# A change to a kernel

A Trainium2 kernel in Tile. Each change is traced through the code before it is run; then its result is given, and at the end why.

## The inputs

From the reference program:

~~~python
D_MODEL = 1024
BATCH = 1
SEQ = 512
DEPTH = 2
EPS = 1e-6
D_FF = 2816
Q_BLOCK = 128
NUM_BUCKETS = 32
MAX_DISTANCE = 1024
ROPE_THETA = 10000.0
NEG_BIG = -1e30
DIFF_HEADS = 4
DIFF_QK_DIM = 32
DIFF_V_DIM = 64
DIL_HEADS = 6
DIL_HEAD_DIM = 64
DIL_PATTERNS = ((128, 1), (512, 4), (2048, 16))
MLA_HEADS = 6
MLA_Q_RANK = 256
MLA_KV_RANK = 128
MLA_NOPE_DIM = 64
MLA_ROPE_DIM = 32
MLA_V_DIM = 64
DIFF_WIDTH = DIFF_HEADS * DIFF_V_DIM
DIL_WIDTH = DIL_HEADS * DIL_HEAD_DIM
MLA_WIDTH = MLA_HEADS * MLA_V_DIM
MIX_WIDTH = DIFF_WIDTH + DIL_WIDTH + MLA_WIDTH
BIAS_HEADS = DIFF_HEADS + DIL_HEADS
IN_SIZES = (DIFF_HEADS * 2 * DIFF_QK_DIM, DIFF_HEADS * 2 * DIFF_QK_DIM, DIFF_WIDTH,
            DIL_WIDTH, DIL_WIDTH, DIL_WIDTH,
            MLA_Q_RANK, MLA_KV_RANK + MLA_ROPE_DIM)
IN_WIDTH = sum(IN_SIZES)
kernel_name = 'hybrid_parallel_diff_dilated_mla_encoder'
_drawn_inputs = setup_inputs
def setup_inputs(seed: int = 0) -> dict:
    key = jax.random.key(seed)
    keys = iter(jax.random.split(key, 32))
    L = DEPTH
    def w(shape, fan_in):
        return jax.random.normal(next(keys), shape, jnp.float32) * fan_in ** -0.5
    def g(shape):
        return 1.0 + 0.05 * jax.random.normal(next(keys), shape, jnp.float32)
    return {
        'x': jax.random.normal(next(keys), (BATCH, SEQ, D_MODEL), jnp.float32),
        'rel_bias': 0.5 * jax.random.normal(next(keys), (NUM_BUCKETS, BIAS_HEADS), jnp.float32),
        'ffn1_norm': g((L, D_MODEL)),
        'ffn1_wg': w((L, D_MODEL, D_FF), D_MODEL),
        'ffn1_wu': w((L, D_MODEL, D_FF), D_MODEL),
        'ffn1_wd': w((L, D_FF, D_MODEL), D_FF),
        'mix_norm': g((L, D_MODEL)),
        'w_in': w((L, D_MODEL, IN_WIDTH), D_MODEL),
        'diff_q_norm': g((L, DIFF_QK_DIM)),
        'diff_k_norm': g((L, DIFF_QK_DIM)),
        'diff_lambda': 0.1 * jax.random.normal(next(keys), (L, 4, DIFF_QK_DIM), jnp.float32),
        'diff_subln': g((L, DIFF_V_DIM)),
        'dil_q_norm': g((L, DIL_HEAD_DIM)),
        'dil_k_norm': g((L, DIL_HEAD_DIM)),
        'mla_q_norm': g((L, MLA_Q_RANK)),
        'mla_q_up': w((L, MLA_Q_RANK, MLA_HEADS * (MLA_NOPE_DIM + MLA_ROPE_DIM)), MLA_Q_RANK),
        'mla_kv_norm': g((L, MLA_KV_RANK)),
        'mla_kv_up': w((L, MLA_KV_RANK, MLA_HEADS * (MLA_NOPE_DIM + MLA_V_DIM)), MLA_KV_RANK),
        'mla_qn': g((L, MLA_NOPE_DIM + MLA_ROPE_DIM)),
        'mla_kn': g((L, MLA_NOPE_DIM + MLA_ROPE_DIM)),
        'w_o': w((L, MIX_WIDTH, D_MODEL), MIX_WIDTH),
        'ffn2_norm': g((L, D_MODEL)),
        'ffn2_wg': w((L, D_MODEL, D_FF), D_MODEL),
        'ffn2_wu': w((L, D_MODEL, D_FF), D_MODEL),
        'ffn2_wd': w((L, D_FF, D_MODEL), D_FF),
    }
def setup_inputs(seed=0):
    import zlib
    import numpy as np
    out = dict(_drawn_inputs(seed))
    spreads = {}
    factors = {'diff_q_norm': 2.886,
     'dil_q_norm': 8.0,
     'dil_k_norm': 8.0,
     'mla_q_norm': 8.0,
     'mla_kv_norm': 7.051,
     'mla_qn': 8.0,
     'mla_kn': 8.0}
    for name, (base, spread) in spreads.items():
        noise = np.random.default_rng([zlib.crc32(name.encode()), seed]).standard_normal(out[name].shape)
        drawn = base * np.exp(spread * noise) if base else spread * noise
        out[name] = __import__('jax').numpy.asarray(drawn.astype(out[name].dtype))
    for name, factor in factors.items():
        out[name] = (out[name] * factor).astype(out[name].dtype)
    return out
~~~

## The kernel

This version passes the check below. Parts that the changes do not touch are left out, as marked.

~~~python
import math
from contextlib import ExitStack
import numpy as np
import concourse.bass as bass
import concourse.tile as tile
from concourse import mybir
from concourse.masks import make_identity
from concourse._compat import with_exitstack
F32 = mybir.dt.float32
F32R = mybir.dt.float32r
AF = mybir.ActivationFunctionType
ALU = mybir.AluOpType
AX = mybir.AxisListType
PSUM = bass.MemoryType.PSUM
DRAM = bass.MemoryType.DRAM
P = 128
D = 1024
S = 512
L = 2
FF = 2816
KD = D // P
NT = S // P
EPS = 1e-6
BIG = 3.0e38
DIFF_H, DIL_H, MLA_H = 4, 6, 6
HEADS = DIFF_H + DIL_H
C_DQ, C_DV, C_LQ, C_LV, C_MQ = 0, 512, 768, 1536, 1920
LAG_T, LAG_AV, PREP = 2, 3, 1
FF_GROUPS = (2, 4, 4, 4, 4, 4)
@with_exitstack
def encoder_kernel(ctx: ExitStack, tc, T: dict, out):
    nc = tc.nc
    cp = ctx.enter_context(tc.tile_pool(name="cp", bufs=1))
    sb = ctx.enter_context(tc.tile_pool(name="sb", bufs=1))
    ps = ctx.enter_context(tc.tile_pool(name="ps", bufs=2, space=PSUM))
    dr = ctx.enter_context(tc.tile_pool(name="dr", bufs=1, space=DRAM))
    uid = [0]
    def nm(s):
        uid[0] += 1
        return f"{s}_{uid[0]}"
    def bank(tag):
        return ps.tile([P, 512], F32, tag=tag, bufs=PS_BUFS[tag], name=nm("ps" + tag))
    def t2k(tag, bufs, dt=F32, shape=(P, 512)):
        return sb.tile(list(shape), dt, tag=tag, bufs=bufs, name=nm(tag))
    def small(tag, shape, bufs=3):
        return sb.tile(list(shape), F32, tag=tag, bufs=bufs, name=nm(tag))
    PS_BUFS = {"A": 2, "B": 2, "C": 1, "D": 2, "E": 1}
    N_XG, N_A, N_PT, N_RAW, N_W, N_QK = 16, 6, 2, 2, 4, 8
    def split(hi, lo, src, scale=None):
        if scale is None:
            nc.scalar.activation(hi, src, AF.Copy)
            nc.vector.tensor_tensor(out=lo, in0=src, in1=hi.bitcast(F32), op=ALU.subtract)
        else:
            nc.scalar.activation(hi, src, AF.Copy, scale=scale)
            nc.vector.scalar_tensor_tensor(
                out=lo, in0=src, scalar=scale, in1=hi.bitcast(F32), op0=ALU.mult, op1=ALU.subtract
            )
    def mm3(o, a, b):
        n = len(a)
        for i in range(n):
            (ah, al), (bh, bl) = a[i], b[i]
            nc.tensor.matmul(o, ah, bh, start=(i == 0), stop=False)
            nc.tensor.matmul(o, ah, bl, start=False, stop=False)
            nc.tensor.matmul(o, al, bh, start=False, stop=(i == n - 1))
    ident = cp.tile([P, P], F32, name="ident")
    make_identity(nc, ident)
    ones = cp.tile([P, P], F32, name="ones")
    nc.vector.memset(ones, 1.0)
    nhalf = cp.tile([P, 64], F32, name="nhalf")
    nc.gpsimd.memset(nhalf, -0.5)
    def rstd(dst, ssq, n, cols):
        nc.vector.tensor_scalar(dst, ssq, 1.0 / n, EPS, op0=ALU.mult, op1=ALU.add)
        nc.gpsimd.tensor_tensor(out=dst, in0=dst, in1=nhalf[:, :cols], op=ALU.pow)
    xtok = []
    for t in range(NT):
        xt_ = sb.tile([P, D], F32, tag="whi", bufs=N_W, name=nm("xtok"))
        nc.sync.dma_start(xt_, T["x"][0, t * P:(t + 1) * P, :])
        xtok.append(xt_)
    grow = sb.tile([P, P], F32, tag="zn", bufs=3, name="grow")
    nc.vector.memset(grow, 1.0)
    G_COL = {}
    r0 = 0
    for name in ("ffn1_norm", "mix_norm", "ffn2_norm", "mla_q_norm", "mla_kv_norm"):
        n = T[name].shape[1] // P
        nc.scalar.dma_start(grow[r0:r0 + L * n, :], T[name].rearrange("l (k p) -> (l k) p", p=P))
        G_COL[name] = (r0, n)
        r0 += L * n
    for name, rep, w in (("diff_q_norm", 3, 32), ("diff_k_norm", 3, 32), ("dil_q_norm", 2, 64),
                         ("dil_k_norm", 2, 64), ("mla_qn", 1, 64), ("mla_kn", 1, 64)):
        for j in range(rep):
            nc.scalar.dma_start(grow[r0:r0 + L, j * w:(j + 1) * w], T[name][:, 0:w])
        G_COL[name] = (r0, 1)
        r0 += L
    gT = cp.tile([P, P], F32, name="gT")
    pg = bank("D")
    nc.tensor.transpose(pg[:, :P], grow, ident)
    nc.vector.tensor_copy(gT, pg[:, :P])
    def gcol(name, l, k=0):
        a, n = G_COL[name]
        c = a + l * n + k
        return gT[:, c:c + 1]
    for name, sc in (("diff_q_norm", 32 ** -0.5), ("dil_q_norm", 64 ** -0.5), ("mla_qn", 96 ** -0.5)):
        a, _ = G_COL[name]
        nc.vector.tensor_scalar(gT[:, a:a + L], gT[:, a:a + L], sc, None, op0=ALU.mult)
    xT = [cp.tile([P, S], F32, name=f"xT{k}") for k in range(KD)]
    for k in range(KD):
        px = bank("ABCD"[k % 4])
        for t in range(NT):
            nc.tensor.transpose(px[:, t * P:(t + 1) * P], xtok[t][:, k * P:(k + 1) * P], ident)
        nc.vector.tensor_copy(xT[k], px)
    def norm_operand(name, l):
        xg, sq = [], None
        for k in range(KD):
            h = t2k("xg", N_XG, F32R)
            lo = t2k("xg", N_XG, F32R)
            split(h, lo, xT[k], gcol(name, l, k))
            xg.append((h, lo))
            s_ = t2k("qk", N_QK)
            nc.scalar.activation(s_, xT[k], AF.Square)
            if k == 0:
                sq = t2k("o", 3)
                nc.gpsimd.tensor_copy(sq, s_)
            else:
                nc.gpsimd.tensor_tensor(out=sq, in0=sq, in1=s_, op=ALU.add)
        pst = bank("C")
        for t in range(NT):
            nc.tensor.matmul(pst[:, t:t + 1], sq[:, t * P:(t + 1) * P], ones[:, 0:1], start=True, stop=True)
        r = small("r", [P, NT], 2)
        rstd(r, pst[:, 0:NT], D, NT)
        return xg, r
    def row_bcast(r):
        dg = t2k("qk", N_QK)
        for t in range(NT):
            nc.vector.tensor_scalar(dg[:, t * P:(t + 1) * P], ident, r[:, t:t + 1], None, op0=ALU.mult)
        pb = bank("E")
        nc.tensor.matmul(pb, ones, dg, start=True, stop=True)
        rb = t2k("o", 3)
        nc.vector.tensor_copy(rb, pb)
        return rb
    def wload(src, shape):
        raw = sb.tile(list(shape), F32, tag="raw", bufs=N_RAW, name=nm("raw"))
        nc.sync.dma_start(raw, src)
        return raw
    def wsplit(src, shape):
        h = sb.tile(list(shape), F32R, tag="whi", bufs=N_W, name=nm("whi"))
        lo = sb.tile(list(shape), F32R, tag="wlo", bufs=N_W, name=nm("wlo"))
        split(h, lo, src)
        return h, lo
    def ffn(l, pre, last):
        xg, r = norm_operand(pre + "_norm", l)
        rb = row_bcast(r)
        wg = T[pre + "_wg"][l].rearrange("(k p) c -> p k c", p=P)
        wu = T[pre + "_wu"][l].rearrange("(k p) c -> p k c", p=P)
        wd = T[pre + "_wd"][l].rearrange("(j p) c -> p j c", p=P)
        def gate_up(m, raws, aT):
            i = m % 2
            c = slice(i * P, (i + 1) * P)
            rg, ru = raws
            gh, gl = wsplit(rg[:, :, c], [P, KD, P])
            pG = bank("A")
            mm3(pG, [(gh[:, k, :], gl[:, k, :]) for k in range(KD)], xg)
            uh, ul = wsplit(ru[:, :, c], [P, KD, P])
            pU = bank("B")
            mm3(pU, [(uh[:, k, :], ul[:, k, :]) for k in range(KD)], xg)
            tg = t2k("qk", N_QK)
            nc.vector.tensor_tensor(out=tg, in0=pG, in1=rb, op=ALU.mult)
            sg = t2k("qk", N_QK)
            nc.scalar.activation(sg, tg, AF.Silu)
            tu = t2k("qk", N_QK)
            nc.vector.tensor_tensor(out=tu, in0=pU, in1=rb, op=ALU.mult)
            nc.vector.tensor_tensor(out=tu, in0=tu, in1=sg, op=ALU.mult)
            ah = t2k("a", N_A, F32R)
            al = t2k("a", N_A, F32R) if len(aT) < 2 else t2k("pt", N_PT, F32R)
            split(ah, al, tu)
            aT.append((ah, al))
        def down(m0, gn, aT, final):
            for dp in range(KD // 2):
                rw = wload(wd[:, m0:m0 + gn, 2 * dp * P:2 * (dp + 1) * P], [P, gn, 2 * P])
                for i in range(2):
                    d = 2 * dp + i
                    dh, dl = wsplit(rw[:, :, i * P:(i + 1) * P], [P, gn, P])
                    pY = bank("D")
                    mm3(pY, [(dh[:, j, :], dl[:, j, :]) for j in range(gn)], aT)
                    nc.vector.scalar_tensor_tensor(
                        out=xT[d], in0=pY, scalar=0.5, in1=xT[d], op0=ALU.mult, op1=ALU.add
                    )
                    if final and last:
                        store_out(d)
        m0, pending = 0, None
        for gn in FF_GROUPS:
            aT = []
            for m in range(m0, m0 + gn):
                if m % 2 == 0:
                    cols = slice(m * P, (m + 2) * P)
                    raws = (wload(wg[:, :, cols], [P, KD, 2 * P]), wload(wu[:, :, cols], [P, KD, 2 * P]))
                gate_up(m, raws, aT)
                if m % 2 == 1 and pending is not None:
                    down(*pending, False)
                    pending = None
            pending = (m0, gn, aT)
            m0 += gn
        down(*pending, True)
    def store_out(d):
        po = bank("ABCE"[d % 4])
        for t in range(NT):
            nc.tensor.transpose(po[:, t * P:(t + 1) * P], xT[d][:, t * P:(t + 1) * P], ident)
        o = t2k("qk", N_QK)
        nc.vector.tensor_copy(o, po)
        nc.scalar.dma_start(
            out[0, :, d * P:(d + 1) * P].rearrange("(t p) c -> p t c", p=P),
            o.rearrange("p (t c) -> p t c", t=NT),
        )
    drep, ropeC, ropeS = [], {}, {}
    nlam = cp.tile([P, L], F32, name="nlam")
    subg = cp.tile([P, L, 64], F32, name="subg")
    def setup():
        rb33 = cp.tile([33, HEADS], F32, name="rb33")
        nc.vector.memset(rb33, 0.0)
        nc.vector.memset(rb33[32:33, DIFF_H:HEADS], 1.0)
        nc.scalar.dma_start(rb33[0:32, :], T["rel_bias"])
        oh = sb.tile([33, 1024], F32, tag="zl", bufs=1, name="oh")
        nc.scalar.dma_start(oh, T["c_onehot"])
        vec = sb.tile([HEADS, 1024], F32, tag="zq", bufs=1, name="vec")
        for j in range(2):
            pv = bank("C")
            nc.tensor.matmul(pv[:HEADS, :], rb33, oh[:, j * 512:(j + 1) * 512], start=True, stop=True)
            nc.vector.tensor_copy(vec[:, j * 512:(j + 1) * 512], pv[:HEADS, :])
        dvec = dr.tile([HEADS, 1024], F32, name="dvec")
        nc.scalar.dma_start(dvec, vec)
        drep.extend(dr.tile([P, 1024], F32, name=f"drep{h}") for h in range(HEADS))
        for h in range(HEADS):
            nc.scalar.dma_start(drep[h], dvec[h:h + 1, :].to_broadcast([P, 1024]))
        lamb = sb.tile([P, L, 4, 32], F32, tag="zn", bufs=3, name="lamb")
        nc.scalar.dma_start(lamb, T["diff_lambda"][None, :, :, :].to_broadcast([P, L, 4, 32]))
        lpr = sb.tile([P, L, 2, 32], F32, tag="zn", bufs=3, name="lpr")
        nc.vector.tensor_tensor(out=lpr, in0=lamb[:, :, 0::2, :], in1=lamb[:, :, 1::2, :], op=ALU.mult)
        ldot = cp.tile([P, L, 2], F32, name="ldot")
        nc.vector.tensor_reduce(out=ldot, in_=lpr, axis=AX.X, op=ALU.add)
        lexp = cp.tile([P, L, 2], F32, name="lexp")
        nc.scalar.activation(lexp, ldot, AF.Exp)
        nc.vector.tensor_tensor(out=nlam, in0=lexp[:, :, 1], in1=lexp[:, :, 0], op=ALU.subtract)
        nc.scalar.dma_start(subg, T["diff_subln"][None, :, :].to_broadcast([P, L, 64]))
        for l in range(L):
            li = 0.8 - 0.6 * math.exp(-0.3 * (l + 1))
            nc.vector.tensor_scalar(nlam[:, l:l + 1], nlam[:, l:l + 1], -li, None, op0=ALU.add)
            nc.vector.tensor_scalar(subg[:, l, :], subg[:, l, :], 1.0 - li, None, op0=ALU.mult)
        cs = sb.tile([P, NT, 2, 16], F32, tag="zn", bufs=3, name="cs")
        nc.scalar.dma_start(cs, T["c_rope"].rearrange("(t p) a c -> p t a c", p=P))
        for nme in ("mla_qn", "mla_kn"):
            gr = sb.tile([P, L, 32], F32, tag="zn", bufs=3, name=nm("gr"))
            nc.scalar.dma_start(gr, T[nme][None, :, 64:96].to_broadcast([P, L, 32]))
            for l in range(L):
                c_ = cp.tile([P, NT, 2, 16], F32, name=nm("rc"))
                s_ = cp.tile([P, NT, 2, 16], F32, name=nm("rs"))
                for a in range(2):
                    g_ = gr[:, l, None, a * 16:(a + 1) * 16].to_broadcast([P, NT, 16])
                    nc.vector.tensor_tensor(out=c_[:, :, a, :], in0=cs[:, :, 0, :], in1=g_, op=ALU.mult)
                    g_ = gr[:, l, None, (1 - a) * 16:(2 - a) * 16].to_broadcast([P, NT, 16])
                    nc.vector.tensor_tensor(out=s_[:, :, a, :], in0=cs[:, :, 1, :], in1=g_, op=ALU.mult)
                nc.vector.tensor_scalar(s_[:, :, 0, :], s_[:, :, 0, :], -1.0, None, op0=ALU.mult)
                ropeC[nme, l], ropeS[nme, l] = c_, s_
    def toeplitz(h):
        b = sb.tile([P, 896], F32, tag="toe", bufs=2, name=nm("toe"))
        nc.scalar.dma_start(b, bass.AP(drep[h].tensor, drep[h].offset + 127, [[1023, P], [1, 896]]))
        return b
    def mixer(l):
        xg, r = norm_operand("mix_norm", l)
        win = T["w_in"][l].rearrange("(k p) c -> p k c", p=P)
        def project(c0, n, dst):
            wl_ = []
            def load():
                raw = wload(win[:, :, c0:c0 + n], [P, KD, n])
                for hh in range(2):
                    h, lo = wsplit(raw[:, hh * 4:(hh + 1) * 4, :], [P, 4, n])
                    wl_.extend((h[:, k, :], lo[:, k, :]) for k in range(4))
            def piece(t):
                if t == 0:
                    load()
                pp = bank("A")
                tk = slice(t * P, (t + 1) * P)
                mm3(pp[:, :n], [(a[:, tk], b[:, tk]) for a, b in xg], wl_)
                nc.scalar.activation(dst(t), pp[:, :n], AF.Copy, scale=r[:, t:t + 1])
            return [lambda t=t: piece(t) for t in range(NT)]
        def group_ssq(z, a0, ng, w, rs):
            def piece(t):
                s_ = sb.tile([P, ng, w], F32, tag="zsq", bufs=1, name=nm("zsq"))
                nc.scalar.activation(s_.rearrange("p g d -> p (g d)"), z[:, t, a0 * w:(a0 + ng) * w], AF.Square)
                nc.vector.tensor_reduce(out=rs[:, t, :], in_=s_, axis=AX.X, op=ALU.add)
            return [lambda t=t: piece(t) for t in range(NT)]
        def flat_rstd(rs, w):
            rf = rs.rearrange("p t g -> p (t g)")
            rstd(rf, rf, w, rf.shape[-1])
        def transpose4(zsel, rows, tag="C"):
            pt = bank(tag)
            for t in range(NT):
                nc.tensor.transpose(pt[:rows, t * P:(t + 1) * P], zsel(t), ident)
            return pt
        mixT = []
        def close_pair(o):
            pt = transpose4(lambda t: o[:, t, :], P)
            h = t2k("xg", N_XG, F32R)
            lo = t2k("xg", N_XG, F32R)
            split(h, lo, pt)
            mixT.append((h, lo))
        def norm_heads(z, g, w, rsg, rep):
            zn = sb.tile([P, NT, rep, w], F32, tag="zn", bufs=3, name=nm("zn"))
            for rp in range(rep):
                nc.gpsimd.tensor_tensor(
                    out=zn[:, :, rp, :], in0=z[:, :, g * w:(g + 1) * w],
                    in1=rsg.to_broadcast([P, NT, w]), op=ALU.mult,
                )
            return zn
# ... lines 313 to 316 left out
        zd = sb.tile([P, NT, 512], F32, tag="zd", bufs=1, name=nm("zd"))
# ... lines 318 to 324 left out
        vd = sb.tile([P, NT, 256], F32, tag="v1", bufs=1, name=nm("vd"))
# ... lines 326 to 328 left out
        def pair_of(key, h):
            if h % 2 == 0:
                o_cur[key] = sb.tile([P, NT, P], F32, tag="o", bufs=3, name=nm("o"))
            return o_cur[key]
        def diff_head(h):
# ... lines 334 to 336 left out
            qk = {}
            def prep(c, j):
                g = 2 * h + c
                gname = ("diff_q_norm", "diff_k_norm")[j]
# ... lines 341 to 353 left out
            def score(c, t, pS):
                nc.tensor.matmul(pS, qk[c, 0][:96, t * P:(t + 1) * P], qk[c, 1][:96, :], start=True, stop=True)
            hd.score = score
            hd.v = lambda kt: vd[:, kt, h * 64:(h + 1) * 64]
            def done(av, inv):
                o = pair_of("d", h)
                w = small("dw", [P, NT, 64], 1)
                nc.vector.tensor_tensor(out=w, in0=av, in1=inv, op=ALU.mult)
                w2 = small("dw2", [P, NT, 64], 1)
                nc.scalar.activation(w2, w, AF.Square)
                rr = small("drr", [P, NT], 2)
                nc.vector.tensor_reduce(out=rr, in_=w2, axis=AX.X, op=ALU.add)
                rstd(rr, rr, 64, NT)
                nc.vector.tensor_tensor(out=w, in0=w, in1=rr[:, :, None].to_broadcast([P, NT, 64]), op=ALU.mult)
                nc.vector.tensor_tensor(
                    out=o[:, :, (h % 2) * 64:(h % 2) * 64 + 64], in0=w,
                    in1=subg[:, l, None, :].to_broadcast([P, NT, 64]), op=ALU.mult,
                )
                if h % 2 == 1:
                    late.append(lambda: close_pair(o))
            hd.done = done
            return hd
        zl = sb.tile([P, NT, 768], F32, tag="zl", bufs=1, name=nm("zl"))
        vl = sb.tile([P, NT, 384], F32, tag="v2", bufs=1, name=nm("vl"))
        rsl = [small("rsl", [P, NT, 6], 2) for _ in range(2)]
        fill = []
        for j in range(3):
            fill += project(C_LQ + 256 * j, 256, lambda t, j=j: zl[:, t, 256 * j:256 * (j + 1)])
            if j:
                fill += group_ssq(zl, 6 * (j - 1), 6, 64, rsl[j - 1])
                fill.append(lambda j=j: flat_rstd(rsl[j - 1], 64))
        for j in range(2):
            fill += project(C_LV + 192 * j, 192, lambda t, j=j: vl[:, t, 192 * j:192 * (j + 1)])
        def scaled_out(key, h):
            def done(av, inv):
                o = pair_of(key, h)
                nc.vector.tensor_tensor(out=o[:, :, (h % 2) * 64:(h % 2) * 64 + 64], in0=av, in1=inv, op=ALU.mult)
                if h % 2 == 1:
                    late.append(lambda: close_pair(o))
            return done
        def dil_head(h):
            hd = Head()
            hd.bias = DIFF_H + h
            qk = {}
            def prep(j):
                zn = norm_heads(zl, j * 6 + h, 64, rsl[j][:, :, h:h + 1], 2)
                pt = transpose4(lambda t: zn[:, t].rearrange("p a b -> p (a b)"), P, "CA"[j])
                gc = gcol(("dil_q_norm", "dil_k_norm")[j], l)
                hi = t2k("qk", N_QK, F32R)
                if j == 0:
# ... lines 404 to 408 left out
                    qk[0] = hi
                else:
                    lo = t2k("qk", N_QK, F32R)
                    split(hi, lo, pt, gc)
                    qk[1], qk[2] = hi, lo
            hd.prep = [lambda j=j: prep(j) for j in range(2)]
            def score(c, t, pS):
                q = qk[0][:, t * P:(t + 1) * P]
                nc.tensor.matmul(pS, q, qk[1], start=True, stop=False)
                nc.tensor.matmul(pS, q, qk[2], start=False, stop=True)
            hd.score = score
            hd.v = lambda kt: vl[:, kt, h * 64:(h + 1) * 64]
            hd.done = scaled_out("l", h)
            return hd
        zm = sb.tile([P, NT, 416], F32, tag="zm", bufs=1, name=nm("zm"))
        for j in range(2):
            fill += project(C_MQ + 208 * j, 208, lambda t, j=j: zm[:, t, 208 * j:208 * (j + 1)])
        st = small("mst", [P, 3, NT], 1)
        rqc = small("rqc", [P, 2, NT], 1)
        lat = []
        def lat_stats():
            for t in range(NT):
                for i, (a, b) in enumerate(((0, 256), (256, 384), (384, 416))):
                    s_ = sb.tile([P, 256], F32, tag="zsq", bufs=1, name=nm("zsq"))
                    nc.scalar.activation(s_[:, :b - a], zm[:, t, a:b], AF.Square, accum_out=st[:, i, t:t + 1])
            for i, n in enumerate((256, 128)):
                nc.vector.tensor_scalar(rqc[:, i, :], st[:, i, :], 1.0 / n, EPS, op0=ALU.mult, op1=ALU.add)
            rqcf = rqc.rearrange("p a t -> p (a t)")
            nc.gpsimd.tensor_tensor(out=rqcf, in0=rqcf, in1=nhalf[:, :2 * NT], op=ALU.pow)
        def lat_operand(j):
            pt = transpose4(lambda t: zm[:, t, j * P:(j + 1) * P], P)
            hi = t2k("xg", N_XG, F32R)
            lo = t2k("xg", N_XG, F32R)
            split(hi, lo, pt, gcol("mla_q_norm", l, j) if j < 2 else gcol("mla_kv_norm", l))
            lat.append((hi, lo))
        fill.append(lat_stats)
        fill += [lambda j=j: lat_operand(j) for j in range(3)]
        zq = sb.tile([P, NT, MLA_H, 96], F32, tag="zq", bufs=1, name=nm("zq"))
        vm = sb.tile([P, NT, 384], F32, tag="v1", bufs=1, name=nm("vm"))
        zk = sb.tile([P, NT, MLA_H, 64], F32, tag="zd", bufs=1, name=nm("zk"))
        rq = [small("rsq", [P, NT, 3], 2) for _ in range(2)]
        rk = small("rsk", [P, NT, MLA_H], 1)
        def q_up():
            raw = wload(T["mla_q_up"][l].rearrange("(k p) c -> p k c", p=P), [P, 2, 576])
            for j in range(2):
                h_, l_ = wsplit(raw[:, :, 288 * j:288 * (j + 1)], [P, 2, 288])
                for t in range(NT):
                    tk = slice(t * P, (t + 1) * P)
                    pp = bank("A")
                    mm3(pp[:, :288], [(lat[k][0][:, tk], lat[k][1][:, tk]) for k in range(2)],
                        [(h_[:, k, :], l_[:, k, :]) for k in range(2)])
                    nc.scalar.activation(
                        zq[:, t, 3 * j:3 * j + 3, :].rearrange("p a b -> p (a b)"), pp[:, :288], AF.Copy,
                        scale=rqc[:, 0, t:t + 1],
                    )
        def kv_up():
            raw = wload(T["mla_kv_up"][l], [P, 768])
            for j in range(2):
                h_, l_ = wsplit(raw[:, 384 * j:384 * (j + 1)], [P, 384])
                for t in range(NT):
                    tk = slice(t * P, (t + 1) * P)
                    pp = bank("A")
                    mm3(pp[:, :384], [(lat[2][0][:, tk], lat[2][1][:, tk])], [(h_, l_)])
                    p3 = pp[:, :384].rearrange("p (h c) -> p h c", h=3)
                    nc.scalar.activation(
                        zk[:, t, 3 * j:3 * j + 3, :], p3[:, :, 0:64], AF.Copy, scale=rqc[:, 1, t:t + 1]
                    )
                    nc.vector.tensor_scalar(
                        vm[:, t, 192 * j:192 * (j + 1)].rearrange("p (h c) -> p h c", h=3), p3[:, :, 64:128],
                        rqc[:, 1, t:t + 1], None, op0=ALU.mult,
                    )
        def k_ssq():
            for t in range(NT):
                s_ = sb.tile([P, MLA_H, 64], F32, tag="zsq", bufs=1, name=nm("zsq"))
                nc.scalar.activation(s_, zk[:, t], AF.Square)
                nc.vector.tensor_reduce(out=rk[:, t, :], in_=s_, axis=AX.X, op=ALU.add)
            nc.vector.tensor_tensor(
                out=rk, in0=rk, in1=st[:, 2, :][:, :, None].to_broadcast([P, NT, MLA_H]), op=ALU.add
            )
            flat_rstd(rk, 96)
        kr = small("kr", [P, NT, 32], 1)
        kr2 = small("kr2", [P, NT, 32], 1)
        def rotary():
            c_, s_ = ropeC["mla_kn", l], ropeS["mla_kn", l]
            for a in range(2):
                nc.vector.tensor_tensor(
# ... lines 495 to 500 left out
            nc.vector.tensor_tensor(out=kr, in0=kr, in1=kr2, op=ALU.add)
            c_, s_ = ropeC["mla_qn", l], ropeS["mla_qn", l]
            rot = sb.tile([P, NT, MLA_H, 32], F32, tag="toe", bufs=2, name=nm("rot"))
            for a in range(2):
                nc.vector.tensor_tensor(
                    out=rot[:, :, :, 16 * a:16 * a + 16], in0=zq[:, :, :, 80 - 16 * a:96 - 16 * a],
                    in1=s_[:, :, None, a, :].to_broadcast([P, NT, MLA_H, 16]), op=ALU.mult,
                )
            for a in range(2):
                qs = zq[:, :, :, 64 + 16 * a:80 + 16 * a]
                nc.vector.tensor_tensor(
                    out=qs, in0=qs, in1=c_[:, :, None, a, :].to_broadcast([P, NT, MLA_H, 16]), op=ALU.mult
                )
            nc.vector.tensor_tensor(out=zq[:, :, :, 64:96], in0=zq[:, :, :, 64:96], in1=rot, op=ALU.add)
        fill += [q_up, kv_up]
        for j in range(2):
            fill += group_ssq(zq.rearrange("p t h c -> p t (h c)"), 3 * j, 3, 96, rq[j])
            fill.append(lambda j=j: flat_rstd(rq[j], 96))
        fill += [k_ssq, rotary]
        def mla_head(h):
            hd = Head()
            qk = {}
            def prep(j):
                zn = sb.tile([P, NT, 96], F32, tag="zn", bufs=3, name=nm("zn"))
                if j == 0:
                    nc.gpsimd.tensor_tensor(
                        out=zn, in0=zq[:, :, h, :], in1=rq[h // 3][:, :, h % 3:h % 3 + 1].to_broadcast([P, NT, 96]),
                        op=ALU.mult,
                    )
                else:
                    nc.gpsimd.tensor_tensor(
                        out=zn[:, :, 0:64], in0=zk[:, :, h, :],
                        in1=rk[:, :, h:h + 1].to_broadcast([P, NT, 64]), op=ALU.mult,
                    )
                    nc.gpsimd.tensor_tensor(
                        out=zn[:, :, 64:96], in0=kr, in1=rk[:, :, h:h + 1].to_broadcast([P, NT, 32]), op=ALU.mult
                    )
                pt = transpose4(lambda t: zn[:, t, :], 96, "CA"[j])
                hi = t2k("qk", N_QK, F32R)
                lo = t2k("qk", N_QK, F32R)
                split(hi[:96], lo[:96], pt[:96], gcol(("mla_qn", "mla_kn")[j], l)[:96])
                qk[j] = (hi, lo)
            hd.prep = [lambda j=j: prep(j) for j in range(2)]
            def score(c, t, pS):
                tk = slice(t * P, (t + 1) * P)
                mm3(pS, [(qk[0][0][:96, tk], qk[0][1][:96, tk])], [(qk[1][0][:96, :], qk[1][1][:96, :])])
            hd.score = score
            hd.v = lambda kt: vm[:, kt, h * 64:(h + 1) * 64]
            hd.done = scaled_out("m", h)
            return hd
        late = []
        heads = [diff_head(h) for h in range(DIFF_H)] + [dil_head(h) for h in range(DIL_H)]
        heads += [mla_head(h) for h in range(MLA_H)]
        units = [(hd, t) for hd in heads for t in range(NT)]
        exps, pts = {}, {}
        def stage_score(u):
            hd, t = u
            if t == 0:
                hd.sums = [small(f"sum{c}", [P, NT], 4) for c in range(hd.maps)]
                if hd.bias is not None:
                    hd.toe = toeplitz(hd.bias)
            es = []
            for c in range(hd.maps):
                pS = bank("B")
                hd.score(c, t, pS)
                mx = small("mx", [P, 1], 8)
                e = t2k("a", N_A)
                acc = hd.sums[c][:, t:t + 1]
                if hd.toe is not None:
                    nc.vector.tensor_tensor_reduce(
                        out=e, in0=pS, in1=hd.toe[:, 384 - P * t:896 - P * t], op0=ALU.add, op1=ALU.min,
                        scale=-1.0, scalar=BIG, accum_out=mx,
                    )
                    nc.scalar.activation(e, e, AF.Exp, bias=mx, scale=-1.0, accum_out=acc)
                else:
                    nc.vector.tensor_reduce(out=mx, in_=pS, axis=AX.X, op=ALU.max, negate=True)
                    nc.scalar.activation(e, pS, AF.Exp, bias=mx, accum_out=acc)
                es.append(e)
            if hd.maps == 2:
                rec = small("rec", [P, 1], 8)
                nc.vector.reciprocal(rec, hd.sums[1][:, t:t + 1])
                nc.vector.tensor_tensor(out=rec, in0=rec, in1=hd.sums[0][:, t:t + 1], op=ALU.mult)
                nc.vector.tensor_tensor(out=rec, in0=rec, in1=nlam[:, l:l + 1], op=ALU.mult)
                nc.vector.scalar_tensor_tensor(
                    out=es[0], in0=es[1], scalar=rec, in1=es[0], op0=ALU.mult, op1=ALU.add
                )
            exps[id(hd), t] = es[0]
        def stage_transpose(u):
            hd, t = u
            e = exps.pop((id(hd), t))
            pT = bank("D")
            for kt in range(NT):
                nc.tensor.transpose(pT[:, kt * P:(kt + 1) * P], e[:, kt * P:(kt + 1) * P], ident)
            pt = t2k("pt", N_PT)
            nc.scalar.activation(pt, pT, AF.Copy)
            pts[id(hd), t] = pt
        def stage_av(u):
            hd, t = u
            if t == 0:
                hd.av = bank("E")
            pt = pts.pop((id(hd), t))
            for kt in range(NT):
                nc.tensor.matmul(
                    hd.av[:, t * 64:(t + 1) * 64], pt[:, kt * P:(kt + 1) * P], hd.v(kt),
                    start=(kt == 0), stop=(kt == NT - 1),
                )
            if t == NT - 1:
                inv = small("inv", [P, NT])
                nc.vector.reciprocal(inv, hd.sums[0])
                hd.done(hd.av[:, :256].rearrange("p (t d) -> p t d", t=NT), inv[:, :, None].to_broadcast([P, NT, 64]))
        for f in heads[0].prep:
            f()
        n_diff = DIFF_H * NT
        total_fill = len(fill)
        for i in range(len(units) + LAG_AV):
            if i < len(units):
                hd, t = units[i]
                hi_ = heads.index(hd)
                stage_score(units[i])
                if hi_ + 1 < len(heads):
                    nx = heads[hi_ + 1].prep
                    for k in range(min(t * PREP, len(nx)), min((t + 1) * PREP, len(nx))):
                        nx[k]()
            if 0 <= i - LAG_T < len(units):
                stage_transpose(units[i - LAG_T])
            if 0 <= i - LAG_AV < len(units):
                stage_av(units[i - LAG_AV])
            if i < n_diff - NT:
                k0, k1 = (total_fill * j // (n_diff - NT) for j in (i, i + 1))
                for f in fill[k0:k1]:
                    f()
            elif late:
                late.pop(0)()
        while late:
            late.pop(0)()
        wo = T["w_o"][l].rearrange("(k p) c -> p k c", p=P)
        for dp in range(KD // 2):
            rw = wload(wo[:, :, 2 * dp * P:2 * (dp + 1) * P], [P, KD, 2 * P])
            for i in range(2):
                d = 2 * dp + i
                wh, wl_ = wsplit(rw[:, :, i * P:(i + 1) * P], [P, KD, P])
                pY = bank("A")
                mm3(pY, [(wh[:, k, :], wl_[:, k, :]) for k in range(KD)], mixT)
                nc.vector.tensor_tensor(out=xT[d], in0=pY, in1=xT[d], op=ALU.add)
    ctx.enter_context(tc.manual_schedule(engines={mybir.EngineType.SP}))
    for l in range(L):
        ffn(l, "ffn1", False)
        if l == 0:
            setup()
        mixer(l)
        ffn(l, "ffn2", l == L - 1)
def _shape_constants():
    rel = np.arange(1024) - 511
# ... lines 654 to 660 left out
    mult = (n <= 64).astype(int) + ((n <= 256) & (rel % 4 == 0)) + (rel % 16 == 0)
# ... lines 662 to 667 left out
_INS = ['x', 'rel_bias', 'ffn1_norm', 'ffn1_wg', 'ffn1_wu', 'ffn1_wd', 'mix_norm', 'w_in',
# ... lines 669 to 671 left out
_OUTS = [((1, S, D), 'float32')]
def kernel(**inputs):
    import concourse.bacc as _bacc
    from concourse.bass_utils import run_bass_kernel_spmd as _run
    nc = _bacc.Bacc("TRN2", target_bir_lowering=False, num_devices=1)
    arrays, args = {}, {}
    given = [(n, np.ascontiguousarray(inputs[n])) for n in _INS] + list(_shape_constants().items())
    for name, a in given:
        arrays[f"in_{name}_dram"] = a
        args[name] = nc.dram_tensor(
            f"in_{name}_dram", a.shape, mybir.dt.from_np(a.dtype), kind="ExternalInput"
        ).ap()
    outs = [
        nc.dram_tensor(f"out_{i}_dram", shape, mybir.dt.from_np(np.dtype(dt)), kind="ExternalOutput").ap()
        for i, (shape, dt) in enumerate(_OUTS)
    ]
    with tile.TileContext(nc) as tc:
        encoder_kernel(tc, args, outs[0])
    r = _run(nc, [arrays], core_ids=[0])
    got = tuple(r.results[0][f"out_{i}_dram"] for i in range(len(_OUTS)))
    return got[0]
~~~

## The check

Each version is built for the chip and then run in the instruction-level simulator with its race detector on. The run must end, and the outputs must be finite and agree with the reference within bounds. A version can fail by a data race, a semaphore race, a deadlock, NaN or inf, wrong values, a read of memory that it has not written, or a refusal by the build. The simulator fills memory that was never written with NaN and refuses most reads of bytes that still belong to an earlier tile. Tile gives a tile its slot at its first write; tiles of one tag take their slots in the order in which the code first writes them, while other ready work may be reordered; a deadlock over slots is found when the kernel is built.

## Change 1, to the kernel above

~~~diff
--- before.py
+++ after.py
@@ -71,50 +71,60 @@
     def rstd(dst, ssq, n, cols):
         nc.vector.tensor_scalar(dst, ssq, 1.0 / n, EPS, op0=ALU.mult, op1=ALU.add)
         nc.gpsimd.tensor_tensor(out=dst, in0=dst, in1=nhalf[:, :cols], op=ALU.pow)
+    G_COL = {}
+    big = ("ffn1_norm", "mix_norm", "ffn2_norm", "mla_q_norm", "mla_kv_norm")
+    rep_gains = (("diff_q_norm", 3, 32), ("diff_k_norm", 3, 32), ("dil_q_norm", 2, 64),
+                 ("dil_k_norm", 2, 64), ("mla_qn", 1, 64), ("mla_kn", 1, 64))
+    def gain_columns(width, loads, eng):
+        rows = sb.tile([P, P], F32, tag="zn", bufs=3, name=nm("grow"))
+        nc.gpsimd.memset(rows, 1.0)
+        cols = cp.tile([P, width], F32, name=nm("gT"))
+        r0 = 0
+        for name, n, pieces in loads:
+            for dst, src in pieces:
+                eng.dma_start(rows[r0:r0 + n, dst], src)
+            G_COL[name] = (cols, r0, n // L)
+            r0 += n
+        pg = bank("E")
+        nc.tensor.transpose(pg[:, :P], rows, ident)
+        nc.vector.tensor_copy(cols, pg[:, :width])
+    def big_rows(name):
+        src = T[name].rearrange("l (k p) -> (l k) p", p=P)
+        return name, src.shape[0], [(slice(0, P), src)]
+    gain_columns(16, [big_rows("ffn1_norm")], nc.sync)
     xtok = []
     for t in range(NT):
         xt_ = sb.tile([P, D], F32, tag="whi", bufs=N_W, name=nm("xtok"))
         nc.sync.dma_start(xt_, T["x"][0, t * P:(t + 1) * P, :])
         xtok.append(xt_)
-    grow = sb.tile([P, P], F32, tag="zn", bufs=3, name="grow")
-    nc.vector.memset(grow, 1.0)
-    G_COL = {}
-    r0 = 0
-    for name in ("ffn1_norm", "mix_norm", "ffn2_norm", "mla_q_norm", "mla_kv_norm"):
-        n = T[name].shape[1] // P
-        nc.scalar.dma_start(grow[r0:r0 + L * n, :], T[name].rearrange("l (k p) -> (l k) p", p=P))
-        G_COL[name] = (r0, n)
-        r0 += L * n
-    for name, rep, w in (("diff_q_norm", 3, 32), ("diff_k_norm", 3, 32), ("dil_q_norm", 2, 64),
-                         ("dil_k_norm", 2, 64), ("mla_qn", 1, 64), ("mla_kn", 1, 64)):
-        for j in range(rep):
-            nc.scalar.dma_start(grow[r0:r0 + L, j * w:(j + 1) * w], T[name][:, 0:w])
-        G_COL[name] = (r0, 1)
-        r0 += L
-    gT = cp.tile([P, P], F32, name="gT")
-    pg = bank("D")
-    nc.tensor.transpose(pg[:, :P], grow, ident)
-    nc.vector.tensor_copy(gT, pg[:, :P])
+    r_first = cp.tile([P, NT], F32, name="r_first")
+    for t in range(NT):
+        junk = sb.tile([P, D], F32, tag="wlo", bufs=N_W, name=nm("junk"))
+        nc.scalar.activation(junk, xtok[t], AF.Square, accum_out=r_first[:, t:t + 1])
+    rstd(r_first, r_first, D, NT)
     def gcol(name, l, k=0):
-        a, n = G_COL[name]
+        cols, a, n = G_COL[name]
         c = a + l * n + k
-        return gT[:, c:c + 1]
-    for name, sc in (("diff_q_norm", 32 ** -0.5), ("dil_q_norm", 64 ** -0.5), ("mla_qn", 96 ** -0.5)):
-        a, _ = G_COL[name]
-        nc.vector.tensor_scalar(gT[:, a:a + L], gT[:, a:a + L], sc, None, op0=ALU.mult)
+        return cols[:, c:c + 1]
     xT = [cp.tile([P, S], F32, name=f"xT{k}") for k in range(KD)]
     for k in range(KD):
-        px = bank("ABCD"[k % 4])
+        px = bank("ABCDABDE"[k])
         for t in range(NT):
             nc.tensor.transpose(px[:, t * P:(t + 1) * P], xtok[t][:, k * P:(k + 1) * P], ident)
-        nc.vector.tensor_copy(xT[k], px)
-    def norm_operand(name, l):
-        xg, sq = [], None
+        if k % 2:
+            nc.scalar.activation(xT[k], px, AF.Copy)
+        else:
+            nc.vector.tensor_copy(xT[k], px)
+    def norm_operand(name, l, r=None):
+        xg = []
         for k in range(KD):
             h = t2k("xg", N_XG, F32R)
             lo = t2k("xg", N_XG, F32R)
             split(h, lo, xT[k], gcol(name, l, k))
             xg.append((h, lo))
+        if r is not None:
+            return xg, r
+        for k in range(KD):
             s_ = t2k("qk", N_QK)
             nc.scalar.activation(s_, xT[k], AF.Square)
             if k == 0:
@@ -146,8 +156,8 @@
         lo = sb.tile(list(shape), F32R, tag="wlo", bufs=N_W, name=nm("wlo"))
         split(h, lo, src)
         return h, lo
-    def ffn(l, pre, last):
-        xg, r = norm_operand(pre + "_norm", l)
+    def ffn(l, pre, last, r=None):
+        xg, r = norm_operand(pre + "_norm", l, r)
         rb = row_bcast(r)
         wg = T[pre + "_wg"][l].rearrange("(k p) c -> p k c", p=P)
         wu = T[pre + "_wu"][l].rearrange("(k p) c -> p k c", p=P)
@@ -214,24 +224,31 @@
     nlam = cp.tile([P, L], F32, name="nlam")
     subg = cp.tile([P, L, 64], F32, name="subg")
     def setup():
+        gain_columns(38, [big_rows(n) for n in big[1:]], nc.gpsimd)
+        gain_columns(12, [
+            (n, L, [(slice(j * w, (j + 1) * w), T[n][:, 0:w]) for j in range(rep)]) for n, rep, w in rep_gains
+        ], nc.gpsimd)
+        for name, sc in (("diff_q_norm", 32 ** -0.5), ("dil_q_norm", 64 ** -0.5), ("mla_qn", 96 ** -0.5)):
+            cols, a, _ = G_COL[name]
+            nc.vector.tensor_scalar(cols[:, a:a + L], cols[:, a:a + L], sc, None, op0=ALU.mult)
         rb33 = cp.tile([33, HEADS], F32, name="rb33")
         nc.vector.memset(rb33, 0.0)
         nc.vector.memset(rb33[32:33, DIFF_H:HEADS], 1.0)
-        nc.scalar.dma_start(rb33[0:32, :], T["rel_bias"])
+        nc.gpsimd.dma_start(rb33[0:32, :], T["rel_bias"])
         oh = sb.tile([33, 1024], F32, tag="zl", bufs=1, name="oh")
-        nc.scalar.dma_start(oh, T["c_onehot"])
+        nc.gpsimd.dma_start(oh, T["c_onehot"])
         vec = sb.tile([HEADS, 1024], F32, tag="zq", bufs=1, name="vec")
         for j in range(2):
             pv = bank("C")
             nc.tensor.matmul(pv[:HEADS, :], rb33, oh[:, j * 512:(j + 1) * 512], start=True, stop=True)
             nc.vector.tensor_copy(vec[:, j * 512:(j + 1) * 512], pv[:HEADS, :])
         dvec = dr.tile([HEADS, 1024], F32, name="dvec")
-        nc.scalar.dma_start(dvec, vec)
+        nc.gpsimd.dma_start(dvec, vec)
         drep.extend(dr.tile([P, 1024], F32, name=f"drep{h}") for h in range(HEADS))
         for h in range(HEADS):
-            nc.scalar.dma_start(drep[h], dvec[h:h + 1, :].to_broadcast([P, 1024]))
+            nc.gpsimd.dma_start(drep[h], dvec[h:h + 1, :].to_broadcast([P, 1024]))
         lamb = sb.tile([P, L, 4, 32], F32, tag="zn", bufs=3, name="lamb")
-        nc.scalar.dma_start(lamb, T["diff_lambda"][None, :, :, :].to_broadcast([P, L, 4, 32]))
+        nc.gpsimd.dma_start(lamb, T["diff_lambda"][None, :, :, :].to_broadcast([P, L, 4, 32]))
         lpr = sb.tile([P, L, 2, 32], F32, tag="zn", bufs=3, name="lpr")
         nc.vector.tensor_tensor(out=lpr, in0=lamb[:, :, 0::2, :], in1=lamb[:, :, 1::2, :], op=ALU.mult)
         ldot = cp.tile([P, L, 2], F32, name="ldot")
@@ -239,16 +256,16 @@
         lexp = cp.tile([P, L, 2], F32, name="lexp")
         nc.scalar.activation(lexp, ldot, AF.Exp)
         nc.vector.tensor_tensor(out=nlam, in0=lexp[:, :, 1], in1=lexp[:, :, 0], op=ALU.subtract)
-        nc.scalar.dma_start(subg, T["diff_subln"][None, :, :].to_broadcast([P, L, 64]))
+        nc.gpsimd.dma_start(subg, T["diff_subln"][None, :, :].to_broadcast([P, L, 64]))
         for l in range(L):
             li = 0.8 - 0.6 * math.exp(-0.3 * (l + 1))
             nc.vector.tensor_scalar(nlam[:, l:l + 1], nlam[:, l:l + 1], -li, None, op0=ALU.add)
             nc.vector.tensor_scalar(subg[:, l, :], subg[:, l, :], 1.0 - li, None, op0=ALU.mult)
         cs = sb.tile([P, NT, 2, 16], F32, tag="zn", bufs=3, name="cs")
-        nc.scalar.dma_start(cs, T["c_rope"].rearrange("(t p) a c -> p t a c", p=P))
+        nc.gpsimd.dma_start(cs, T["c_rope"].rearrange("(t p) a c -> p t a c", p=P))
         for nme in ("mla_qn", "mla_kn"):
             gr = sb.tile([P, L, 32], F32, tag="zn", bufs=3, name=nm("gr"))
-            nc.scalar.dma_start(gr, T[nme][None, :, 64:96].to_broadcast([P, L, 32]))
+            nc.gpsimd.dma_start(gr, T[nme][None, :, 64:96].to_broadcast([P, L, 32]))
             for l in range(L):
                 c_ = cp.tile([P, NT, 2, 16], F32, name=nm("rc"))
                 s_ = cp.tile([P, NT, 2, 16], F32, name=nm("rs"))
@@ -376,7 +393,7 @@
         zl = sb.tile([P, NT, 768], F32, tag="zl", bufs=1, name=nm("zl"))
         vl = sb.tile([P, NT, 384], F32, tag="v2", bufs=1, name=nm("vl"))
         rsl = [small("rsl", [P, NT, 6], 2) for _ in range(2)]
-        fill = []
+        fill, fill2 = [], []
         for j in range(3):
             fill += project(C_LQ + 256 * j, 256, lambda t, j=j: zl[:, t, 256 * j:256 * (j + 1)])
             if j:
@@ -420,6 +437,7 @@
             hd.v = lambda kt: vl[:, kt, h * 64:(h + 1) * 64]
             hd.done = scaled_out("l", h)
             return hd
+        n_dil_fill = len(fill)
         zm = sb.tile([P, NT, 416], F32, tag="zm", bufs=1, name=nm("zm"))
         for j in range(2):
             fill += project(C_MQ + 208 * j, 208, lambda t, j=j: zm[:, t, 208 * j:208 * (j + 1)])
@@ -448,35 +466,36 @@
         zk = sb.tile([P, NT, MLA_H, 64], F32, tag="zd", bufs=1, name=nm("zk"))
         rq = [small("rsq", [P, NT, 3], 2) for _ in range(2)]
         rk = small("rsk", [P, NT, MLA_H], 1)
-        def q_up():
-            raw = wload(T["mla_q_up"][l].rearrange("(k p) c -> p k c", p=P), [P, 2, 576])
-            for j in range(2):
-                h_, l_ = wsplit(raw[:, :, 288 * j:288 * (j + 1)], [P, 2, 288])
-                for t in range(NT):
-                    tk = slice(t * P, (t + 1) * P)
-                    pp = bank("A")
-                    mm3(pp[:, :288], [(lat[k][0][:, tk], lat[k][1][:, tk]) for k in range(2)],
-                        [(h_[:, k, :], l_[:, k, :]) for k in range(2)])
-                    nc.scalar.activation(
-                        zq[:, t, 3 * j:3 * j + 3, :].rearrange("p a b -> p (a b)"), pp[:, :288], AF.Copy,
-                        scale=rqc[:, 0, t:t + 1],
-                    )
-        def kv_up():
-            raw = wload(T["mla_kv_up"][l], [P, 768])
-            for j in range(2):
-                h_, l_ = wsplit(raw[:, 384 * j:384 * (j + 1)], [P, 384])
-                for t in range(NT):
-                    tk = slice(t * P, (t + 1) * P)
-                    pp = bank("A")
-                    mm3(pp[:, :384], [(lat[2][0][:, tk], lat[2][1][:, tk])], [(h_, l_)])
-                    p3 = pp[:, :384].rearrange("p (h c) -> p h c", h=3)
-                    nc.scalar.activation(
-                        zk[:, t, 3 * j:3 * j + 3, :], p3[:, :, 0:64], AF.Copy, scale=rqc[:, 1, t:t + 1]
-                    )
-                    nc.vector.tensor_scalar(
-                        vm[:, t, 192 * j:192 * (j + 1)].rearrange("p (h c) -> p h c", h=3), p3[:, :, 64:128],
-                        rqc[:, 1, t:t + 1], None, op0=ALU.mult,
-                    )
+        ups = {}
+        def q_up(j, t):
+            if t == 0:
+                if j == 0:
+                    ups["q"] = wload(T["mla_q_up"][l].rearrange("(k p) c -> p k c", p=P), [P, 2, 576])
+                ups["w"] = wsplit(ups["q"][:, :, 288 * j:288 * (j + 1)], [P, 2, 288])
+            h_, l_ = ups["w"]
+            tk = slice(t * P, (t + 1) * P)
+            pp = bank("A")
+            mm3(pp[:, :288], [(lat[k][0][:, tk], lat[k][1][:, tk]) for k in range(2)],
+                [(h_[:, k, :], l_[:, k, :]) for k in range(2)])
+            nc.scalar.activation(
+                zq[:, t, 3 * j:3 * j + 3, :].rearrange("p a b -> p (a b)"), pp[:, :288], AF.Copy,
+                scale=rqc[:, 0, t:t + 1],
+            )
+        def kv_up(j, t):
+            if t == 0:
+                if j == 0:
+                    ups["kv"] = wload(T["mla_kv_up"][l], [P, 768])
+                ups["w"] = wsplit(ups["kv"][:, 384 * j:384 * (j + 1)], [P, 384])
+            h_, l_ = ups["w"]
+            tk = slice(t * P, (t + 1) * P)
+            pp = bank("A")
+            mm3(pp[:, :384], [(lat[2][0][:, tk], lat[2][1][:, tk])], [(h_, l_)])
+            p3 = pp[:, :384].rearrange("p (h c) -> p h c", h=3)
+            nc.scalar.activation(zk[:, t, 3 * j:3 * j + 3, :], p3[:, :, 0:64], AF.Copy, scale=rqc[:, 1, t:t + 1])
+            nc.vector.tensor_scalar(
+                vm[:, t, 192 * j:192 * (j + 1)].rearrange("p (h c) -> p h c", h=3), p3[:, :, 64:128],
+                rqc[:, 1, t:t + 1], None, op0=ALU.mult,
+            )
         def k_ssq():
             for t in range(NT):
                 s_ = sb.tile([P, MLA_H, 64], F32, tag="zsq", bufs=1, name=nm("zsq"))
@@ -512,11 +531,13 @@
                     out=qs, in0=qs, in1=c_[:, :, None, a, :].to_broadcast([P, NT, MLA_H, 16]), op=ALU.mult
                 )
             nc.vector.tensor_tensor(out=zq[:, :, :, 64:96], in0=zq[:, :, :, 64:96], in1=rot, op=ALU.add)
-        fill += [q_up, kv_up]
         for j in range(2):
-            fill += group_ssq(zq.rearrange("p t h c -> p t (h c)"), 3 * j, 3, 96, rq[j])
-            fill.append(lambda j=j: flat_rstd(rq[j], 96))
-        fill += [k_ssq, rotary]
+            fill2 += [lambda j=j, t=t: q_up(j, t) for t in range(NT)]
+            fill2 += group_ssq(zq.rearrange("p t h c -> p t (h c)"), 3 * j, 3, 96, rq[j])
+            fill2.append(lambda j=j: flat_rstd(rq[j], 96))
+        for j in range(2):
+            fill2 += [lambda j=j, t=t: kv_up(j, t) for t in range(NT)]
+        fill2 += [k_ssq, rotary]
         def mla_head(h):
             hd = Head()
             qk = {}
@@ -610,29 +631,32 @@
                 hd.done(hd.av[:, :256].rearrange("p (t d) -> p t d", t=NT), inv[:, :, None].to_broadcast([P, NT, 64]))
         for f in heads[0].prep:
             f()
-        n_diff = DIFF_H * NT
-        total_fill = len(fill)
-        for i in range(len(units) + LAG_AV):
-            if i < len(units):
-                hd, t = units[i]
-                hi_ = heads.index(hd)
-                stage_score(units[i])
-                if hi_ + 1 < len(heads):
-                    nx = heads[hi_ + 1].prep
-                    for k in range(min(t * PREP, len(nx)), min((t + 1) * PREP, len(nx))):
-                        nx[k]()
-            if 0 <= i - LAG_T < len(units):
-                stage_transpose(units[i - LAG_T])
-            if 0 <= i - LAG_AV < len(units):
-                stage_av(units[i - LAG_AV])
-            if i < n_diff - NT:
-                k0, k1 = (total_fill * j // (n_diff - NT) for j in (i, i + 1))
-                for f in fill[k0:k1]:
+        spread = {}
+        for i0, i1, fs in (
+            (0, 11, fill[:n_dil_fill]), (11, 18, fill[n_dil_fill:]), (DIFF_H * NT + LAG_AV, 35, fill2)
+        ):
+            for k, f in enumerate(fs):
+                spread.setdefault(i0 + k * (i1 - i0) // len(fs), []).append(f)
+        if True:
+            for i in range(len(units) + LAG_AV):
+                if i < len(units):
+                    hd, t = units[i]
+                    hi_ = heads.index(hd)
+                    stage_score(units[i])
+                    if hi_ + 1 < len(heads):
+                        nx = heads[hi_ + 1].prep
+                        for k in range(min(t * PREP, len(nx)), min((t + 1) * PREP, len(nx))):
+                            nx[k]()
+                if 0 <= i - LAG_T < len(units):
+                    stage_transpose(units[i - LAG_T])
+                if 0 <= i - LAG_AV < len(units):
+                    stage_av(units[i - LAG_AV])
+                for f in spread.get(i, ()):
                     f()
-            elif late:
+                if late and i > 18:
+                    late.pop(0)()
+            while late:
                 late.pop(0)()
-        while late:
-            late.pop(0)()
         wo = T["w_o"][l].rearrange("(k p) c -> p k c", p=P)
         for dp in range(KD // 2):
             rw = wload(wo[:, :, 2 * dp * P:2 * (dp + 1) * P], [P, KD, 2 * P])
@@ -644,7 +668,7 @@
                 nc.vector.tensor_tensor(out=xT[d], in0=pY, in1=xT[d], op=ALU.add)
     ctx.enter_context(tc.manual_schedule(engines={mybir.EngineType.SP}))
     for l in range(L):
-        ffn(l, "ffn1", False)
+        ffn(l, "ffn1", False, r_first if l == 0 else None)
         if l == 0:
             setup()
         mixer(l)
@@ -685,7 +709,7 @@
         nc.dram_tensor(f"out_{i}_dram", shape, mybir.dt.from_np(np.dtype(dt)), kind="ExternalOutput").ap()
         for i, (shape, dt) in enumerate(_OUTS)
     ]
-    with tile.TileContext(nc) as tc:
+    with tile.TileContext(nc, schedule_with_timeline_sim=True) as tc:
         encoder_kernel(tc, args, outs[0])
     r = _run(nc, [arrays], core_ids=[0])
     got = tuple(r.results[0][f"out_{i}_dram"] for i in range(len(_OUTS)))
~~~

### Trace

1. The diff hunk by hunk.
   - `gain_columns`, `big_rows`: one `grow`/`gT` becomes three `rows` (tag "zn") and three `cols` (16, 38, 12 columns), through bank E; `G_COL` holds `(cols, r0, n // L)`.
   - `xtok` loads follow the first gains; `junk` (tag "wlo") and `r_first` [P, 4] are new.
   - `xT`: banks "ABCDABDE", odd k evacuated by ScalarE.
   - `norm_operand`: two loops, early return when `r` is given; `ffn` passes `r`.
   - `setup`: later gains, scaling, all DMAs moved to the gpsimd queue.
   - `fill`, `fill2`, `n_dil_fill`; `q_up` and `kv_up` per (j, t), with `ups`.
   - Main loop: `spread`; `late` popped only for i > 18.
   - `ffn1` of layer 0 gets `r_first`; `schedule_with_timeline_sim=True`.

2. Gain columns. `ffn1_norm` is [2, 1024], so 16 rows and width 16. The second call has mix 16 (rows 0–15), ffn2 16 (16–31), mla_q 2·2 = 4 (32–35), mla_kv 2 (36–37): 38. The third has six names of 2 rows: 12. `n // L` gives 8, 8, 8, 2, 1 and 1. `gcol("mla_kv_norm", 1)` is column 36 + 1 = 37, the last. Are unloaded cells of `rows` NaN at the transpose? `nc.gpsimd.memset(rows, 1.0)` covers all 128×128 cells, and Tile orders memset, DMA and transpose on the tile. The gpsimd memset touches SBUF only. `pg[:, :width]` is written by the transpose over 128 columns.

3. Availability of each gain. `ffn(0, "ffn1")` asks only for `ffn1_norm`, loaded at once. The mix, ffn2, q, kv and head gains come in `setup()`, called before `mixer(0)`. The scaling by 32**-0.5, 64**-0.5 and 96**-0.5 reads `cols, a, _` and hits the two rows' columns over all partitions, as the old code scaled `gT`. Values match.

4. `r_first`. `xtok[t]` has token t·128+p on partition p and all 1024 features along the free axis. Square with `accum_out=r_first[:, t:t + 1]` gives the sum of x² per token, columns 0, 1, 2, 3. The old path gave `pst[p, t]`, the same sum. `rstd(r_first, r_first, D, NT)` works in place and its pow uses `nhalf[:, :4]`, already set. The `junk` tile is 4096 bytes, equal to a [P, 8, 128] wlo tile; four tiles fit four slots and each is released after its activation. xtok's four whi slots go free after the transposes and squares, before `wsplit` needs them.

5. `xT` banks: A, B, C, D, A, B, D, E. Pool counts 2, 2, 1, 2, 1 make eight banks. E was used by the first gains and is released by the copy to `cols`. ScalarE may read PSUM and write SBUF, so the odd copies are legal. Tile's dependencies cover bank sharing.

6. `norm_operand` in two loops: 16 xg tiles are written first, then eight "qk" tiles. The second loop writes no xg, so neither tag waits in a circle on the other. `xT` does not change between the loops.

7. `setup` on gpsimd. No DMA transposes, so the software queue may carry them. Tag "zn" with 3 slots gets rows, rows, lamb, lpr, cs, gr, gr in that order; lpr waits for the first `rows`, whose only reader is its transpose, and cs waits until one of the tiles before it is released. No tile that waits for an earlier tile's slot is needed to release that earlier tile. Is `drep` still ordered against its reader? It was written and read on the ACT queue; now gpsimd writes it and ACT reads it in `toeplitz` through `bass.AP(drep[h].tensor, ...)`. The DMA page of the Trainium skill states that sharing a queue never ordered two DMAs: a semaphore wait is needed. So the old queue was no protection to lose, and the order rests on Tile's dependency on the same `tensor` handle in both versions. Last element: 127 + 127·1023 + 895 = 130943, under 131072.

8. The spread of `fill`. Up to `n_dil_fill`: 3·4 project pieces, 2·(4+1) statistics, 2·4 value pieces = 30. Item 29 lands at 29·11 // 30 = 10. The first dilated head's preps run while head 3 scores, i = 12 and 13. `zl` and `rsl` are ready by 10. `vl` is first read by `stage_av` of unit 16 at i = 19.

9. The second group has 8 project pieces, `lat_stats`, 3 `lat_operand`: 12 items in 11..18. Item 0 is at 11, item 8 at 11 + 56 // 12 = 15, item 11 at 11 + 77 // 12 = 17. They run in list order, so `zm` is complete before the statistics.

10. The third: two times (4 + 4 + 1), then 8, then 2 = 28 items from 19 to 35. Item 0 at 19; first kv item (18) at 19 + 288 // 28 = 29; item 27 (`rotary`) at 19 + 432 // 28 = 34. The first MLA head's preps occur at i = 36 and 37. Thus `zq`, `zk`, `kr`, `rq`, `rk` are traced before they are read. `vm` is read from i = 43.

11. Shared one-slot tags. `vm` shares "v1" with `vd`; unit 15's `stage_av` reads `vd` at i = 18, and `vm` is first written at 29. `zk` shares "zd" with `zd`; head 3's preps end by i = 11. No first write precedes in the code a reader on which its slot depends.

12. `ups`. `ups["w"]` is replaced at q (0,0), q (1,0), kv (0,0), kv (1,0), and read by that j's four pieces. The statistics between them make no `wsplit`. `ups["q"]` takes one of two raw slots until q (1,0); kv takes the other. SP's fixed order holds q, kv, then the `wo` loads, so no load waits on a reader that needs a later SP load.

13. Could xg deadlock? The mixer's 16 are last read by the MQ projections, then 6 lat tiles, then mixT. Diff pairs close at i = 19 and 20; dilated pairs are appended at 26 and 34. Through i = 34 that is 4 pairs, 8 tiles, plus 6 = 14 of 16. The next dilated pair comes at 42, after `kv_up` releases lat. In all 16 mixT tiles fit. The order of `mixT` stays diff, dilated, MLA, matching `wo`.

14. "o", 3 slots: diff pairs are first written at i = 6 and 14, dilated at 22; closings at 19 and 20 free the first two. "toe": `rot` is written at 34 while head 8's table (i = 32–35) holds one slot and head 7's is free after 31; head 9 asks at 36, after a slot can clear. `rot` needs 3072 bytes against 3584.

15. Space: new persistent columns are 64 + 152 + 48 + 16 = 280 bytes against 512 before. The bodies of `diff_head` preps and of `rotary` are partly left out; the diff leaves them unchanged.

16. Weighing: no fault was found. The riskiest new access is the ACT read of `drep` written from gpsimd, closed by the shared `drep[h].tensor` that Tile tracks; next is slot order under the new scheduler flag, for which the counts in steps 11–14 show no cycle. The forecast is that the version passes.

Verdict before the run: it passes the check (chance of passing: 86 in 100).

### Result

The version passed the check.

## Why change 1 passed

A near version deadlocked:

~~~text
DeadlockException: Deadlock detected!
Tile zn_899_4874 (needed by I-4875, InstTensorTensor from kernel.py::327) is waiting for a slot of tag 'zn' of pool 'sb' (bufs=3); all of that tag's slots are held by zn_841_4682, zn_861_4748, zn_884_4826.
Tile psA_824_4619 (needed by I-4620, InstMatmult from kernel.py::64) is waiting for a slot of tag 'A' of pool 'ps' (bufs=2); all of that tag's slots are held by psA_822_4607, psA_823_4613.
Tile whi_1337_6352 (needed by I-6354, InstActivation from kernel.py::53) is waiting for a slot of tag 'whi' of pool 'sb' (bufs=4); all of that tag's slots are held by whi_1330_6290, whi_1333_6320, whi_820_4603, whi_826_4631.
[cut]
~~~

From that version to this one (the hunks that bear on the fault; 2 others are left out):

~~~diff
--- before.py
+++ after.py
@@ -26,6 +26,4 @@
 HEADS = DIFF_H + DIL_H
 C_DQ, C_DV, C_LQ, C_LV, C_MQ = 0, 512, 768, 1536, 1920
-ET = mybir.EngineType
-MSET = {ET.PE}
 LAG_T, LAG_AV, PREP = 2, 3, 1
 FF_GROUPS = (2, 4, 4, 4, 4, 4)
@@ -396,5 +394,5 @@
         vl = sb.tile([P, NT, 384], F32, tag="v2", bufs=1, name=nm("vl"))
         rsl = [small("rsl", [P, NT, 6], 2) for _ in range(2)]
-        fill = []
+        fill, fill2 = [], []
         for j in range(3):
             fill += project(C_LQ + 256 * j, 256, lambda t, j=j: zl[:, t, 256 * j:256 * (j + 1)])
@@ -440,4 +438,5 @@
             hd.done = scaled_out("l", h)
             return hd
+        n_dil_fill = len(fill)
         zm = sb.tile([P, NT, 416], F32, tag="zm", bufs=1, name=nm("zm"))
         for j in range(2):
@@ -532,9 +532,11 @@
                 )
             nc.vector.tensor_tensor(out=zq[:, :, :, 64:96], in0=zq[:, :, :, 64:96], in1=rot, op=ALU.add)
-        fill += [q_up, kv_up]
         for j in range(2):
-            fill += group_ssq(zq.rearrange("p t h c -> p t (h c)"), 3 * j, 3, 96, rq[j])
-            fill.append(lambda j=j: flat_rstd(rq[j], 96))
-        fill += [k_ssq, rotary]
+            fill2 += [lambda j=j, t=t: q_up(j, t) for t in range(NT)]
+            fill2 += group_ssq(zq.rearrange("p t h c -> p t (h c)"), 3 * j, 3, 96, rq[j])
+            fill2.append(lambda j=j: flat_rstd(rq[j], 96))
+        for j in range(2):
+            fill2 += [lambda j=j, t=t: kv_up(j, t) for t in range(NT)]
+        fill2 += [k_ssq, rotary]
         def mla_head(h):
             hd = Head()
@@ -630,7 +632,11 @@
         for f in heads[0].prep:
             f()
-        n_diff = DIFF_H * NT
-        total_fill = len(fill)
-        with tc.manual_schedule(engines=MSET):
+        spread = {}
+        for i0, i1, fs in (
+            (0, 11, fill[:n_dil_fill]), (11, 18, fill[n_dil_fill:]), (DIFF_H * NT + LAG_AV, 35, fill2)
+        ):
+            for k, f in enumerate(fs):
+                spread.setdefault(i0 + k * (i1 - i0) // len(fs), []).append(f)
+        if True:
             for i in range(len(units) + LAG_AV):
                 if i < len(units):
@@ -646,9 +652,7 @@
                 if 0 <= i - LAG_AV < len(units):
                     stage_av(units[i - LAG_AV])
-                if i < n_diff - NT:
-                    k0, k1 = (total_fill * j // (n_diff - NT) for j in (i, i + 1))
-                    for f in fill[k0:k1]:
-                        f()
-                elif late:
+                for f in spread.get(i, ()):
+                    f()
+                if late and i > 18:
                     late.pop(0)()
             while late:
~~~

The weakest place is the one-slot tags "v1" and "zd". `vm` takes `vd`'s slot and `zk` takes `zd`'s, and each bank A tile of `kv_up` is emptied by writes to both.

The near version's fill list has 56 items, so `q_up` (42) and `kv_up` (43) ran at i = 9. `vd` is read by `stage_av` up to i = 18. `with tc.manual_schedule(engines=MSET):` held TensorE to code order, so those later matmuls stood behind `kv_up`'s third tile. That tile needs a bank A slot, freed only after a write to `vm`, which waits for `vd`'s slot.

The message fits: `whi_820`, then psA_822, 823 and 824, then `whi_826`, is the numbering of `kv_up`'s two halves. The "zn" and later "whi" waits are likely consequences.

Here `fill2` starts at `DIFF_H * NT + LAG_AV` = 19, its first `kv_up` piece runs at 29, and TensorE is not pinned. The first kernel also ran `kv_up` at i = 9 and passed; there TensorE was free to take the later matmuls first. Which of the two edits alone would suffice here is not run.

The deciding rule, from the check above and the message: a tile of a one-slot tag waits for its tag's slot until the previous tile's last access has finished.

On a chip. No chip run of this version is shown, and a pass in the simulator leaves that open.

The trace in hindsight. Step 11 decided it: unit 15 reads `vd` at i = 18 and `vm` is first written at 29, with `zd`'s last preps by 11. Step 16 ranked the `drep` read as riskiest, while the near run points to the slot order of step 11. The result settles, for the simulator, the doubts over the gpsimd-written `drep` and the slot order under the scheduler flag. Step 15 admits left-out lines; step 11's end of head 3's preps also leans on the partly omitted `diff_head`.

To carry over. When filler work moves in a loop or an engine is pinned to code order, check for each one-slot tag that the old tile's last access precedes the new tile's first write on that engine, including matmuls blocked through PSUM slots.
